# A change to a kernel

A Trainium2 kernel in Tile. Each change is traced through the code before it is run; then its result is given, and at the end why.

## The inputs

From the reference program:

~~~python
D_MODEL = 1024
BATCH = 1
SEQ = 1024
DEPTH = 2
LRU_WIDTH = D_MODEL
LRU_BLOCKS = 8
LRU_BLOCK = LRU_WIDTH // LRU_BLOCKS
CONV_WIDTH = 4
LRU_C = 8.0
HEAD_DIM = 64
N_Q_HEADS = D_MODEL // HEAD_DIM
N_KV_HEADS = 2
GQA_GROUP = N_Q_HEADS // N_KV_HEADS
ATTN_WIDTH = N_Q_HEADS * HEAD_DIM
KV_WIDTH = N_KV_HEADS * HEAD_DIM
WINDOW = 128
REL_BUCKETS = 32
REL_MAX_DIST = 128
CHUNK = 128
GMLP_WIDTH = 2 * D_MODEL
GMLP_GROUPS = 8
GMLP_GROUP_DIM = GMLP_WIDTH // GMLP_GROUPS
EPS = 1e-6
N_EVEN = (DEPTH + 1) // 2
N_ODD = DEPTH // 2
IN_A_SPLITS = (LRU_WIDTH, LRU_WIDTH, ATTN_WIDTH, KV_WIDTH, KV_WIDTH, ATTN_WIDTH)
IN_A_WIDTH = sum(IN_A_SPLITS)
OUT_A_WIDTH = LRU_WIDTH + ATTN_WIDTH
IN_C_WIDTH = 3 * GMLP_WIDTH
kernel_name = "hybrid_rglru_swa_sink_chunked_gmlp"
~~~

The reference program's inputs, by name, type and shape:

~~~text
x: float32 [1, 1024, 1024]
norm_a: float32 [1, 1024]
w_in_a: float32 [1, 1024, 4352]
conv_w: float32 [1, 4, 1024]
conv_b: float32 [1, 1024]
gate_a_w: float32 [1, 8, 128, 128]
gate_a_b: float32 [1, 1024]
gate_x_w: float32 [1, 8, 128, 128]
gate_x_b: float32 [1, 1024]
lru_lambda: float32 [1, 1024]
q_norm_g: float32 [1, 64]
k_norm_g: float32 [1, 64]
sinks: float32 [1, 16]
w_out_a: float32 [1, 2048, 1024]
rel_bias: float32 [32, 16]
norm_c: float32 [1, 1024]
w_in_c: float32 [1, 1024, 6144]
ln_v_g: float32 [1, 2048]
ln_v_b: float32 [1, 2048]
spatial_w: float32 [1, 8, 128, 128]
spatial_b: float32 [1, 8, 128]
w_out_c: float32 [1, 2048, 1024]
~~~

## The kernel

This version passes the check below. Parts that the changes do not touch are left out, as marked.

~~~python
import math
from contextlib import ExitStack
import numpy as np
import concourse.bass as bass
import concourse.tile as tile
from concourse import mybir
from concourse.masks import make_identity
from concourse._compat import with_exitstack
F32 = mybir.dt.float32
F32R = mybir.dt.float32r
AF = mybir.ActivationFunctionType
ALU = mybir.AluOpType
AX = mybir.AxisListType
ET = mybir.EngineType
P = 128
S = 1024
D = 1024
# ... lines 18 to 43 left out
def trunk_kernel(
    ctx, tc, x, norm_a, w_in_a, conv_w, conv_b, gate_a_w, gate_a_b, gate_x_w, gate_x_b,
    lru_lambda, q_norm_g, k_norm_g, sinks, w_out_a, rel_bias, norm_c, w_in_c, ln_v_g,
    ln_v_b, spatial_w, spatial_b, w_out_c, onehot, out,
):
    nc = tc.nc
    ctx.enter_context(tc.manual_schedule(engines={ET.PE}))
    w_in_a, w_out_a, w_in_c, w_out_c = w_in_a[0], w_out_a[0], w_in_c[0], w_out_c[0]
    x, out = x[0], out[0]
    const = ctx.enter_context(tc.tile_pool(name="const", bufs=1))
    big = ctx.enter_context(tc.tile_pool(name="big", bufs=16))
    wpool = ctx.enter_context(tc.tile_pool(name="wpool", bufs=5))
    rawpool = ctx.enter_context(tc.tile_pool(name="rawpool", bufs=2))
    ps = ctx.enter_context(tc.tile_pool(name="ps", bufs=8, space=bass.MemoryType.PSUM))
    dram = ctx.enter_context(tc.tile_pool(name="dram", bufs=1, space=bass.MemoryType.DRAM))
    def bank(name):
        return ps.tile([P, 512], F32, tag="p", name=name)
    def big_tile(dt, name):
        return big.tile([P, 2048], dt, tag="m", name=name)
    specs = []
    index = {}
    def add_spec(key, src):
        index[key] = len(specs)
        specs.append(src)
    def cols_k4(w, kh, c0):
        return w[kh * 512:(kh + 1) * 512, c0:c0 + 256].rearrange("(k p) c -> p k c", p=P)
    def cols_k8(w, c0):
        return w[:, c0:c0 + P].rearrange("(k p) c -> p k c", p=P)
    def cols_k2(w, r0, c0):
        return w[r0:r0 + 256, c0:c0 + 512].rearrange("(k p) c -> p k c", p=P)
    for kh in range(2):
        add_spec(("kv", kh), cols_k4(w_in_a, kh, C_K))
# ... lines 76 to 91 left out
            raws[j] = rawpool.tile([P, specs[j].shape[1], specs[j].shape[2]], F32, tag="raw", name=f"raw{j}")
            nc.sync.dma_start(out=raws[j], in_=specs[j])
    def load_weights(i, prefetch=True):
        for j in range(len(wtiles), min(i, last_spec[0]) + 1):
            fetch_weights(j)
            hi = wpool.tile(list(raws[j].shape), F32R, tag="wh", name=f"wh{j}")
# ... lines 98 to 100 left out
            wtiles.append((hi, lo))
# ... lines 102 to 107 left out
    def mm3(acc, lh, ll, rh, rl, first, last, shared=False):
        nc.tensor.matmul(acc, lhsT=lh, rhs=rh, start=first, stop=False, skip_group_check=shared)
        nc.tensor.matmul(acc, lhsT=lh, rhs=rl, start=False, stop=False, skip_group_check=shared)
        nc.tensor.matmul(acc, lhsT=ll, rhs=rh, start=False, stop=last, skip_group_check=shared)
# ... lines 112 to 119 left out
    def power_rsqrt(dst, mean, width, name):
        m = small.tile([P, width], F32, tag="rsq", name=name)
        nc.vector.tensor_scalar(out=m, in0=mean[0], scalar1=mean[1], scalar2=EPS, op0=ALU.mult, op1=ALU.add)
        nc.gpsimd.tensor_tensor(out=dst, in0=m, in1=half_neg[:, :width], op=ALU.pow)
    small = ctx.enter_context(tc.tile_pool(name="small", bufs=4))
    def norm_rs(xt, t, pool):
        xs = pool.tile([P, D], F32, tag="x4k", name=f"nxs{t}", bufs=3)
        ss = small.tile([P, 1], F32, tag="nss", name=f"nss{t}")
        nc.scalar.activation(out=xs, in_=xt, func=AF.Square, accum_out=ss)
        rs = small.tile([P, 1], F32, tag="nrs", name=f"nrs{t}")
        power_rsqrt(rs, (ss, 1.0 / D), 1, f"nm{t}")
        return xs, rs
    def norm_mul(xt, xs, rs, gain, parts=1):
        n = D // parts
        for i in range(parts):
            sl = slice(i * n, (i + 1) * n)
            nc.vector.scalar_tensor_tensor(out=xs[:, sl], in0=xt[:, sl], scalar=rs, in1=gain[:, sl],
                                           op0=ALU.mult, op1=ALU.mult)
    def h_tiles(tag):
        return [[[big_tile(F32R, f"{tag}{part}{i}{j}").rearrange("p (k s) -> p k s", k=4) for j in range(2)]
# ... lines 140 to 142 left out
    def norm_transpose(xs, name, hh, hl, t):
        for i in range(2):
            pt = bank(f"pt{name}_{i}")
            for k in range(4):
                nc.tensor.transpose(pt[:, k * P:(k + 1) * P], xs[:, (4 * i + k) * P:(4 * i + k + 1) * P], ident)
# ... lines 148 to 154 left out
        wh, wl = weight(*key)
# ... lines 156 to 169 left out
    pre = p0.enter_context(tc.tile_pool(name="pre", bufs=1, reuse_waits="tile"))
    xps = {}
    def load_x(t):
        if t % 2 == 0:
            xps[t // 2] = big_tile(F32, f"xp{t // 2}").rearrange("p (t c) -> p t c", t=2)
# ... lines 175 to 189 left out
    kt = [big_tile(F32R, f"kt{h}").rearrange("p (r s) -> p r s", r=2) for h in range(NKV)]
    v_tiles = [big_tile(F32R, f"vt{i}")[:, :1536].rearrange("p (b h c) -> p b h c", b=4, h=NKV) for i in range(2)]
    def kv_pass(t, w_part, h_part, first, last):
        if first:
            kst[t] = bank(f"pk{t}")
        hs = (hh, hl)[h_part]
        for kh in range(2):
            w = weight("kv", kh)[w_part]
            for k in range(4):
                kk = kh * 4 + k
                nc.tensor.matmul(kst[t][:, :256], lhsT=h_at(hs, kk, t * P, P), rhs=w[:, k, :],
                                 start=first and kk == 0, stop=last and kk == 7)
    def kv_raw(t):
        kraw = pre.tile([P, 256], F32, tag="kraw", name=f"kraw{t}", bufs=2)
# ... lines 204 to 207 left out
        sq = pre.tile([P, P], F32, tag="ksq", name=f"ksq{t}", bufs=2)
        nc.vector.tensor_tensor(out=sq, in0=kraw[:, :P], in1=kraw[:, :P], op=ALU.mult)
        ss = small.tile([P, 2], F32, tag="kss", name=f"kss{t}")
        nc.vector.tensor_reduce(out=ss, in_=sq.rearrange("p (h d) -> p h d", d=HD), axis=AX.X, op=ALU.add)
# ... lines 212 to 215 left out
    def k_norm(t):
        kraw, rs = kst[t]
        kn = pre.tile([P, 2, HD], F32, tag="kn", name=f"kn{t}", bufs=2)
# ... lines 219 to 221 left out
        ks_h = pre.tile([P, 2, 2, HD], F32R, tag="ks_h", name=f"ks_h{t}", bufs=2)
        ks_l = pre.tile([P, 2, 2, HD], F32R, tag="ks_l", name=f"ks_l{t}", bufs=2)
# ... lines 224 to 226 left out
    def k_transpose(t, ks_h, ks_l):
        pt = bank(f"pkt{t}")
        for h in range(2):
            for r, ks in enumerate((ks_h, ks_l)):
# ... lines 231 to 235 left out
    def col(r0, n):
        return cols[:, r0 + n:r0 + n + 1]
# ... lines 238 to 241 left out
    def load_consts():
# ... lines 243 to 245 left out
        for r0, src in ((R_CONV_B, conv_b), (R_GAB, gate_a_b), (R_GXB, gate_x_b), (R_LAM, lru_lambda)):
            nc.sync.dma_start(out=rows[r0:r0 + 8, :], in_=src[0].rearrange("(k p) -> k p", p=P))
# ... lines 248 to 259 left out
    yb = [None] * 4
    def gb_step(c, f, half, khalf):
        if yb[c] is None:
            yb[c] = big_tile(F32, f"yb{c}").rearrange("p (f s) -> p f s", f=2)
        if khalf == 0:
            gb_acc[0] = bank(f"gb{c}_{f}_{half}")
        acc = gb_acc[0]
        proj_stationary_w(acc, ("gb", 2 * c + f), hh, hl, half * 512, khalf * 4, khalf * 4 + 4)
        return (yb[c][:, f, half * 512:(half + 1) * 512], acc) if khalf == 1 else None
    def gb_silu(c):
        nc.scalar.activation(out=yb[c], in_=yb[c], func=AF.Silu)
    def gb_part(c, f, half):
        for kh in range(2):
            evac = gb_step(c, f, half, kh)
        nc.scalar.copy(out=evac[0], in_=evac[1])
    def decay_consts():
        lam = cols[:, R_LAM:R_LAM + 8]
        sp = [const.tile([P, 8], F32, name=f"sp{i}") for i in range(5)]
        tt, stt, tsc = nc.vector.tensor_tensor, nc.vector.scalar_tensor_tensor, nc.vector.tensor_scalar
        tsc(out=sp[0], in0=lam, scalar1=-1.0, scalar2=None, op0=ALU.mult)
        tt(out=sp[1], in0=sp[0], in1=lam, op=ALU.max)
        nc.vector.memset(sp[2], math.exp(-1.0))
        nc.gpsimd.tensor_tensor(out=sp[2], in0=sp[2], in1=sp[1], op=ALU.pow)
        tsc(out=sp[3], in0=sp[2], scalar1=2.0, scalar2=None, op0=ALU.add)
        nc.vector.reciprocal(out=sp[3], in_=sp[3])
        tt(out=sp[2], in0=sp[2], in1=sp[3], op=ALU.mult)
        tt(out=sp[3], in0=sp[2], in1=sp[2], op=ALU.mult)
        tsc(out=sp[4], in0=sp[3], scalar1=1.0 / 17.0, scalar2=None, op0=ALU.mult)
        for i in range(15, 1, -2):
            stt(out=sp[4], in0=sp[4], scalar=1.0 / i, in1=sp[3], op0=ALU.add, op1=ALU.mult)
        stt(out=sp[4], in0=sp[4], scalar=1.0, in1=sp[2], op0=ALU.add, op1=ALU.mult)
        tsc(out=sp[0], in0=sp[0], scalar1=0.0, scalar2=None, op0=ALU.max)
        stt(out=sp[4], in0=sp[4], scalar=2.0, in1=sp[0], op0=ALU.mult, op1=ALU.add)
        tsc(out=c_full, in0=sp[4], scalar1=-8.0, scalar2=None, op0=ALU.mult)
        tsc(out=c_half, in0=sp[4], scalar1=-4.0, scalar2=None, op0=ALU.mult)
# ... lines 295 to 298 left out
    def mul_next(t):
        if t < NT:
            norm_mul(xts[t], *xsr[t], gain_a, parts=2 if t < 2 else 1)
# ... lines 302 to 352 left out
    at = p1.enter_context(tc.tile_pool(name="at", bufs=2, reuse_waits="tile"))
    units = [(c, b) for c in range(4) for b in range(NT)]
    state = [dict() for _ in units]
# ... lines 356 to 365 left out
    def q_step(hc, j):
        c, half = divmod(hc, 2)
        p, kh = divmod(j, 2)
        if kh == 0:
            q_state["acc"] = bank(f"pq{hc}_{p}")
        proj_stationary_w(q_state["acc"], ("q", c, p), hh, hl, half * 512, kh * 4, kh * 4 + 4)
        return kh == 1
    def q_parts(hc, p):
# ... lines 374 to 379 left out
        sq = at.tile([P, 4, P], F32, tag="sq", name=f"sq{hc}_{p}", bufs=1)
# ... lines 381 to 387 left out
    def q_stats(hc, p, sq):
        acc = bank(f"st{hc}_{p}")
        for b in range(4):
            nc.tensor.matmul(acc[:, 2 * b:2 * b + 2], lhsT=sq[:, b, :], rhs=pair_ones, start=True, stop=True)
        m = small.tile([P, 8], F32, tag="qm", name=f"qm{hc}_{p}", bufs=2)
        rs = small.tile([P, 8], F32, tag="qrs", name=f"qrs{hc}_{p}", bufs=5)
        rms = small.tile([P, 8], F32, tag="qrms", name=f"qrms{hc}_{p}", bufs=5)
        nc.vector.tensor_scalar(out=m, in0=acc[:, :8], scalar1=1.0 / HD, scalar2=EPS, op0=ALU.mult, op1=ALU.add)
        nc.gpsimd.tensor_tensor(out=rs, in0=m, in1=half_neg, op=ALU.pow)
        nc.gpsimd.tensor_tensor(out=rms, in0=m, in1=rs, op=ALU.mult)
        q_state[hc][1].append((rs, rms))
# ... lines 399 to 407 left out
    def att_s(u):
        c, b = units[u]
        st = state[u]
        kv = c // 2
        e, k0 = st["e"], st["k0"]
# ... lines 413 to 418 left out
        for hp in range(2):
            acc = bank(f"ps{u}_{hp}")
# ... lines 421 to 426 left out
            for j in range(2):
                h = 2 * hp + j
                nc.vector.tensor_tensor_reduce(
                    out=e[:, h, k0:256], in0=acc[:, j * 256:j * 256 + kw], in1=e[:, h, k0:256],
                    scale=rs[:, 2 * (b % 4) + j:2 * (b % 4) + j + 1],
                    scalar=sink_bc[:, 4 * c + h:4 * c + h + 1], op0=ALU.add, op1=ALU.max,
# ... lines 433 to 436 left out
        nc.vector.tensor_tensor(out=es, in0=sink_bc[:, 4 * c:4 * c + 4], in1=nm, op=ALU.add)
        st["nm"], st["sums"], st["es"] = nm, sums, es
    def att_exp(u):
        st = state[u]
        e = st["e"][:, :, st["k0"]:256]
        for h in range(4):
            nc.scalar.activation(out=e[:, h], in_=e[:, h], func=AF.Exp,
                                 bias=st["nm"][:, h:h + 1], accum_out=st["sums"][:, h:h + 1])
        nc.scalar.activation(out=st["es"], in_=st["es"], func=AF.Exp)
    def att_scale(u):
        st = state[u]
        e = st["e"][:, :, st["k0"]:256]
        den = small.tile([P, 4], F32, tag="den", name=f"den{u}")
        nc.vector.tensor_tensor(out=den, in0=st["sums"], in1=st["es"], op=ALU.add)
# ... lines 451 to 453 left out
    def att_pt(u):
        c, b = units[u]
        st = state[u]
        st["ph"], st["pl"] = [None, None], [None, None]
        for half in range(0 if b else 1, 2):
            pt = bank(f"ppt{u}_{half}")
            for h in range(4):
                nc.tensor.transpose(pt[:, h * P:(h + 1) * P], st["e"][:, h, half * P:(half + 1) * P], ident)
            ph = at.tile([P, 2, 2, P], F32R, tag=f"ph{half}", name=f"ph{u}_{half}", bufs=1)
            pl = at.tile([P, 2, 2, P], F32R, tag=f"pl{half}", name=f"pl{u}_{half}", bufs=1)
# ... lines 464 to 466 left out
            st["ph"][half], st["pl"][half] = ph, pl
    def att_pv(u):
        c, b = units[u]
        st = state[u]
# ... lines 471 to 473 left out
        for par in range(2):
            o = acc[:, par * 256:(par + 1) * 256]
            for n, half in enumerate(halves):
                blk = b - 1 + half
                vt = v_tiles[blk // 4][:, blk % 4, kv, par * HD:par * HD + P]
                ph = st["ph"][half][:, par].rearrange("p j s -> p (j s)")
                pl = st["pl"][half][:, par].rearrange("p j s -> p (j s)")
# ... lines 481 to 485 left out
        st["acc"], st["ot"] = acc, ot
    def att_out(u):
        c, b = units[u]
        acc, ot = state[u]["acc"], state[u]["ot"]
        nc.vector.tensor_tensor(out=ot[0:HD, :], in0=acc[0:HD, 0:256], in1=ot[0:HD, :], op=ALU.add)
        nc.vector.tensor_tensor(out=ot[HD:P, :], in0=acc[HD:P, 256:512], in1=ot[HD:P, :], op=ALU.add)
        y = yb[c][:, :, b * P:(b + 1) * P]
# ... lines 493 to 496 left out
    def mix_a_part(n, kind, half, khalf):
        if khalf == 0:
            mix_acc[n, kind, half] = bank(f"{kind}{n}_{half}")
        proj_stationary_w(mix_acc[n, kind, half], (kind, n), hh, hl, half * 512, khalf * 4, khalf * 4 + 4)
    def mix_a_product(n, kind):
        for half in range(2):
            for kh in range(2):
                mix_a_part(n, kind, half, kh)
    def mix_a_first(b):
        if b == 0:
            za0[0] = big_tile(F32, "za0").rearrange("p (i s) -> p i s", i=2)
        i, half, kh = b // 4, (b // 2) % 2, b % 2
        mix_a_part(0, ("za", "ga")[i], half, kh)
        return (za0[0][:, i, half * 512:(half + 1) * 512], mix_acc[0, ("za", "ga")[i], half]) if kh else None
# ... lines 511 to 521 left out
    for t in range(NU + 2):
        c, b = divmod(t, NT)
# ... lines 524 to 541 left out
            evac = gb_step(c + 1, b // 4, (b // 2) % 2, b % 2) if c < 3 else mix_a_first(b)
        else:
            for kh in range(2):
                mix_a_part(1, "ga", t - NU, kh)
        if 1 <= t <= NU:
            att_scale(t - 1)
        if new and b in SPLIT_STEPS:
            load_weights(SPLIT_STEPS[b] + 4 * c)
        if q_done:
            q_stats(hc, j // 2, q_parts(hc, j // 2))
        if evac:
            nc.scalar.copy(out=evac[0], in_=evac[1])
        if t >= 2:
            att_pv(t - 2)
        if new:
            att_s(t)
        if t >= 2:
            att_out(t - 2)
    manual.__exit__(None, None, None)
    p1.close()
    def load_x1(src, tiles):
        for i in range(len(tiles), len(tiles) + 2):
            xt = big_tile(F32, "x1").rearrange("p (t c) -> p t c", t=2)
            nc.sync.dma_start(out=xt, in_=src[i * 256:(i + 1) * 256, :].rearrange("(t p) c -> p t c", p=P))
            tiles.append(xt)
    def split_a(hi, lo, src):
        hi, lo = [part.rearrange("p (k s) -> p k s", k=2) for part in (hi, lo)]
        nc.scalar.copy(out=hi, in_=src)
        nc.vector.tensor_tensor(out=lo, in0=src, in1=hi.bitcast(F32), op=ALU.subtract)
        return hi, lo
    def split_b(src, name):
        hi = wpool.tile([P, 2, 512], F32R, tag="wh", name=f"wh_{name}")
        lo = wpool.tile([P, 2, 512], F32R, tag="wl", name=f"wl_{name}")
        nc.scalar.copy(out=hi, in_=src)
        nc.vector.tensor_tensor(out=lo, in0=src, in1=hi.bitcast(F32), op=ALU.subtract)
        return hi, lo
    def load_quarter(alloc, w, r0, nh):
        ts = []
        for j in range(2):
            ts.append(alloc(j))
            nc.sync.dma_start(out=ts[j], in_=cols_k2(w, r0 + 256 * j, nh * 512))
        return ts
    def raw_quarter(w, r0, nh, name):
        return load_quarter(lambda j: rawpool.tile([P, 2, 512], F32, tag="raw", name=f"{name}{j}"), w, r0, nh)
    def winograd(acc_tiles, pool_of, w, parts, b11, b21, first_a, done, after):
# ... lines 587 to 649 stand in the diff
                    pa.append(first_a)
                else:
                    parts_tile = big_tile(F32R, f"wa{s}_{j}")
                    pa.append(split_a(parts_tile[:, :1024], parts_tile[:, 1024:], src_a[j]))
                pb.append(split_b(src_b[j], f"w{s}_{j}"))
            return pa, pb
# ... lines 656 to 671 stand in the diff
                [(j, m) for j in range(2) for m in range(4)]
            for j, m in order:
# ... lines 674 to 686 stand in the diff
    ahead[0] = 4
    ya = [None] * 4
    p3 = ExitStack()
    ma = p3.enter_context(tc.tile_pool(name="ma", bufs=1, reuse_waits="tile"))
    def mix_a_conv(n):
        if n == 0:
            z = za0[0][:, 0, :]
        else:
            z = ma.tile([P, S], F32, tag="z", name=f"z{n}")
            for h in range(2):
                nc.scalar.copy(out=z[:, h * 512:(h + 1) * 512], in_=mix_acc[n, "za", h])
        xa = ma.tile([P, S], F32, tag="xa", name=f"xa{n}", bufs=2)
        nc.scalar.activation(out=xa, in_=z, func=AF.Identity, scale=col(R_CONV_W + 24, n), bias=col(R_CONV_B, n))
        for d in range(1, 4):
            nc.vector.scalar_tensor_tensor(out=xa[:, d:], in0=z[:, :S - d], scalar=col(R_CONV_W + 8 * (3 - d), n),
                                           in1=xa[:, d:], op0=ALU.mult, op1=ALU.add)
        return xa
    def mix_a_split(n, xa):
        xh = ma.tile([P, S], F32R, tag="xh", name=f"xh{n}")
        xl = ma.tile([P, S], F32R, tag="xl", name=f"xl{n}")
        nc.scalar.copy(out=xh, in_=xa)
        nc.vector.tensor_tensor(out=xl, in0=xa, in1=xh.bitcast(F32), op=ALU.subtract)
        return xa, xh, xl
    def mix_a_silu(n):
        sg = ma.tile([P, S], F32, tag="sg", name=f"sg{n}")
        if n % 2 == 0:
            ya[n // 2] = big_tile(F32, f"ya{n // 2}").rearrange("p (f s) -> p f s", f=2)
        y = ya[n // 2][:, n % 2, :]
        for h in range(2):
            sl = slice(h * 512, (h + 1) * 512)
            ga = mix_acc[n, "ga", h] if n else za0[0][:, 1, sl]
            nc.scalar.activation(out=sg[:, sl], in_=ga, func=AF.Sigmoid)
            nc.vector.tensor_tensor(out=y[:, sl], in0=ga, in1=sg[:, sl], op=ALU.mult)
        return y
    def mix_a_gates(n, xa, xh, xl):
        gr = ma.tile([P, 2, P], F32, tag="gr", name=f"gr{n}")
        nc.sync.dma_start(out=gr[:, 0, :], in_=gate_a_w[0, n])
        nc.sync.dma_start(out=gr[:, 1, :], in_=gate_x_w[0, n])
        gh = ma.tile([P, 2, P], F32R, tag="gh", name=f"gh{n}")
        gl = ma.tile([P, 2, P], F32R, tag="gl", name=f"gl{n}")
        nc.scalar.copy(out=gh, in_=gr)
        nc.vector.tensor_tensor(out=gl, in0=gr, in1=gh.bitcast(F32), op=ALU.subtract)
        r = ma.tile([P, S], F32, tag="r", name=f"r{n}", bufs=2)
        it = ma.tile([P, S], F32, tag="it", name=f"it{n}")
        for j, (dst, brow) in enumerate(((r, R_GAB), (it, R_GXB))):
            for h in range(2):
                sl = slice(h * 512, (h + 1) * 512)
                acc = bank(f"gt{n}_{j}_{h}")
                mm3(acc, gh[:, j, :], gl[:, j, :], xh[:, sl], xl[:, sl], True, True)
                nc.scalar.activation(out=dst[:, sl], in_=acc, func=AF.Sigmoid, bias=col(brow, n))
        return r, it, xa
    def mix_a_scan(n, r, it, xa):
# ... lines 739 to 741 left out
        nc.vector.scalar_tensor_tensor(out=em, in0=r, scalar=1.0, in1=em, op0=ALU.add, op1=ALU.mult)
        nc.gpsimd.tensor_tensor(out=it, in0=it, in1=xa, op=ALU.mult)
        nc.vector.scalar_tensor_tensor(out=r, in0=em, scalar=2.0, in1=em, op0=ALU.add, op1=ALU.mult)
        nc.scalar.activation(out=r, in_=r, func=AF.Sqrt, scale=-1.0)
        nc.vector.tensor_scalar(out=em, in0=em, scalar1=1.0, scalar2=None, op0=ALU.add)
        nc.vector.tensor_tensor(out=it, in0=it, in1=r, op=ALU.mult)
        nc.vector.tensor_tensor_scan(out=r, data0=em, data1=it, initial=0.0, op0=ALU.mult, op1=ALU.add)
# ... lines 749 to 756 left out
    ys = [mix_a_silu(0)]
    conv = mix_a_conv(1)
    manual.__exit__(None, None, None)
    ys.append(mix_a_silu(1))
    gates = mix_a_gates(0, *split)
    split = mix_a_split(1, conv)
    mix_a_out(ys[0], mix_a_scan(0, *gates))
# ... lines 764 to 767 left out
    mix_a_out(ys[1], mix_a_scan(1, *gates))
# ... lines 769 to 783 left out
    b11 = raw_quarter(w_out_a, 1024, 0, "rawa")
    first = split_a(ma.tile([P, S], F32R, tag="xh", name="first_a0"), ma.tile([P, S], F32R, tag="xl", name="first_a1"),
                    yb[0][:, :, 0:512])
    mix_a_product(7, "ga")
    mix_a_out(mix_a_silu(7), r)
    p3.close()
    p4 = ExitStack()
    late = {"po": p4.enter_context(tc.tile_pool(name="po", bufs=1, reuse_waits="tile"))}
    h1h, h1l = [[None] * 2 for _ in range(2)], [[None] * 2 for _ in range(2)]
    st_all = const.tile([P, NT, 8, 6], F32, name="st_all")
    def v_stats(t, g, src):
        for i in range(2):
            nc.vector.bn_stats(out=st_all[:, t, g + i, :], in_=src[:, i * 256:(i + 1) * 256])
    def v_tile(t):
        acc = bank(f"v0_{t}")
        for k in range(8):
            wh, wl = weight("v", k // 2)
            mm3(acc, h_at(h1h, k, t * P, P), h_at(h1l, k, t * P, P), wh[:, k % 2, :], wl[:, k % 2, :],
                k == 0, k == 7)
        vst = late["vp"].tile([P, 1024], F32, tag="vst", name=f"vst{t}", bufs=4)[:, :512]
        nc.scalar.copy(out=vst, in_=acc)
        v_stats(t, 0, acc)
        nc.sync.dma_start(out=vdram[0:2, :, t, :].rearrange("g p c -> p g c"),
                          in_=vst.rearrange("p (g c) -> p g c", g=2))
    def x1_row(t):
        return x1[t // 2][:, t % 2, :]
    def norm_c_transpose(t):
        for hs, part in ((h1h, "h"), (h1l, "l")):
            for i in range(2):
                if hs[i][t // 4] is None:
                    hs[i][t // 4] = big_tile(F32R, f"g{part}{i}{t // 4}").rearrange("p (k s) -> p k s", k=4)
        norm_transpose(x1_row(t), f"c{t}", h1h, h1l, t)
    def x1_done(t, nh, dst):
        if nh == 1 - t // 4:
            xt = x1_row(t)
            nc.sync.dma_start(out=x1dram[t * P:(t + 1) * P, :], in_=xt)
            _, rs = norm_rs(xt, f"c{t}", late["po"])
            norm_mul(xt, xt, rs, late["gain_c"])
    def out_a_after(s, j, m):
        if s == 0 and j == 0 and m == 0:
            load_x1(x, x1)
        if s == 7 and (j, m) == (0, 0):
            late["gain_c"] = late["po"].tile([P, D], F32, tag="gain_c", name="gain_c")
            nc.sync.dma_start(out=late["gain_c"], in_=rows_bc(norm_c[0], D))
        if s == 12 and j == 1 and m in (1, 3):
            norm_c_transpose(m // 2)
        if s == 13 and j == 1 and m in (0, 1):
            norm_c_transpose(2 + m)
    b21_tile = big_tile(F32, "b21").rearrange("p (j k s) -> p j k s", j=2, k=2)
# ... lines 833 to 839 stand in the diff
    late["vp"] = p5.enter_context(tc.tile_pool(name="vp", bufs=1, reuse_waits="tile"))
    for t in range(4):
        v_tile(t)
        norm_c_transpose(4 + t)
    (b11, b12), (b21, b22) = [[(h1h[i][j], h1l[i][j]) for j in range(2)] for i in range(2)]
    tsum = [[big_tile(F32R, f"t{i}{part}").rearrange("p (k s) -> p k s", k=4) for part in "hl"] for i in range(4)]
    whole = {}
    def token_sum(i):
        if i == 0:
            tiles = [late["vp"].tile([P, 2, 512], F32, tag=f"vsum{j}", name=f"t0w{j}") for j in range(2)]
            whole[0] = [tiles[k // 2][:, k % 2, :] for k in range(4)]
        elif i == 1:
            whole[1] = [late["vp"].tile([P, 512], F32, tag="sum", name=f"t1w{k}", bufs=4) for k in range(4)]
        p, q = ((b12, b11), (b22, 0), (b22, b12), (b21, 1))[i]
        for k in range(4):
            eng = nc.vector if k % 2 == 0 else nc.gpsimd
            dst = whole[i % 2][k]
            ph, pl = [part[:, k, :].bitcast(F32) for part in p]
            if i % 2 == 0:
                qh, ql = [part[:, k, :].bitcast(F32) for part in q]
                eng.tensor_tensor(out=dst, in0=ph, in1=qh, op=ALU.subtract)
                eng.tensor_tensor(out=dst, in0=dst, in1=pl, op=ALU.add)
                eng.tensor_tensor(out=dst, in0=dst, in1=ql, op=ALU.subtract)
            else:
                eng.tensor_tensor(out=dst, in0=pl, in1=whole[q][k], op=ALU.subtract)
                eng.tensor_tensor(out=dst, in0=dst, in1=ph, op=ALU.add)
    def token_sum_split(i):
        for k in range(4):
            hi, lo = [part[:, k, :] for part in tsum[i]]
            nc.scalar.copy(out=hi, in_=whole[i % 2][k])
            nc.vector.tensor_tensor(out=lo, in0=whole[i % 2][k], in1=hi.bitcast(F32), op=ALU.subtract)
    def v_operands(vc):
        raw = []
        for d in range(2):
            for kh in range(2):
                pool, tag = (late["vp"], f"raw{kh}") if d else (rawpool, "raw")
                raw.append(pool.tile([P, 4, 256], F32, tag=tag, name=f"rawv{vc}_{d}{kh}"))
                nc.sync.dma_start(out=raw[-1], in_=cols_k4(w_in_c, kh, GW + vc * 512 + d * 256))
        a11, a12, a21, a22 = raw
        sums, ops = [], []
        def make(i):
            if i == 2:
                sums.extend(late["vp"].tile([P, 4, 256], F32, tag=f"vsum{j}", name=f"vs{vc}_{j}") for j in range(2))
                nc.gpsimd.tensor_tensor(out=sums[0], in0=a21, in1=a22, op=ALU.add)
                nc.gpsimd.tensor_tensor(out=sums[1], in0=sums[0], in1=a11, op=ALU.subtract)
            elif i == 4:
                nc.gpsimd.tensor_tensor(out=a11, in0=a11, in1=a21, op=ALU.subtract)
            elif i == 5:
                nc.gpsimd.tensor_tensor(out=a12, in0=a12, in1=sums[1], op=ALU.subtract)
            src = [a11, a12, *sums[::-1], a11, a12, a22][i] if i > 1 else raw[i]
            hi = wpool.tile([P, 4, 256], F32R, tag="wh", name=f"whv{vc}_{i}")
            lo = wpool.tile([P, 4, 256], F32R, tag="wl", name=f"wlv{vc}_{i}")
            nc.scalar.copy(out=hi, in_=src)
            nc.vector.tensor_tensor(out=lo, in0=src, in1=hi.bitcast(F32), op=ALU.subtract)
            ops.append((hi, lo))
# ... lines 895 to 904 left out
    bops = {"b11": b11, "b21": b21, "b22": b22, "t1": tsum[0], "t2": tsum[1], "t3": tsum[2], "t4": tsum[3]}
    plan = [(0, False, "b11"), (1, False, "b21"), (0, True, "t2"), (2, False, "t1"), (0, True, "t3"), (2, True, "b22"),
            (0, True, "t4")]
    def run(steps):
        for f, *args in steps:
            f(*args)
    def v_chunk(vc, ops, steps):
        sets = [[bank(f"v{vc}_{j}_{i}") for i in range(2)] for j in range(3)]
        vs = [late["vp"].tile([P, 1024], F32, tag="vst", name=f"vst{vc}_{j}", bufs=4) for j in range(4)]
        for i, (j, adds, bop) in enumerate(plan):
            (ah, al), (bh, bl) = ops[i], bops[bop]
            for m in range(4):
                acc = sets[j][m // 2][:, (m % 2) * 256:(m % 2 + 1) * 256]
                for k in range(4):
                    tok = slice(m * P, (m + 1) * P)
                    mm3(acc, bh[:, k, tok], bl[:, k, tok], ah[:, k, :], al[:, k, :], not adds and k == 0 and m % 2 == 0, k == 3,
                        shared=True)
            first = i in (0, 2, 3)
            q = {0: 0, 1: 0, 2: 1, 3: 3, 4: 3, 5: 1, 6: 2}[i]
            for h in range(2):
                dst = vs[q][:, h * 512:(h + 1) * 512]
                if first or i == 6:
                    nc.scalar.copy(out=dst, in_=sets[j][h])
                else:
                    nc.vector.tensor_tensor(out=dst, in0=sets[j][h], in1=dst, op=ALU.add)
            if not first:
                d, th = divmod(q, 2)
# ... lines 932 to 935 left out
            run(steps.get(i, []))
    def group_operands(kind, g):
        c0 = (2 * GW if kind == "g" else 0) + g * 256
        raw = []
        for kh in range(2):
            raw.append(rawpool.tile([P, 4, 256], F32, tag="raw", name=f"raw{kind}{g}_{kh}"))
            nc.sync.dma_start(out=raw[kh], in_=w_in_c[kh * 512:(kh + 1) * 512, c0:c0 + 256].rearrange("(k p) c -> p k c", p=P))
        (a11, a12), (a21, a22) = [[raw[kh][:, :, d * P:(d + 1) * P] for kh in range(2)] for d in range(2)]
        sums = []
        ops = []
        def add_up(i):
            sums.append(late["vp"].tile([P, 4, P], F32, tag="sum", name=f"s{i}{kind}{g}", bufs=4))
            p, q, op = ((a21, a22, ALU.add), (sums[0], a11, ALU.subtract), (a11, a21, ALU.subtract),
                        (a12, sums[1 % len(sums)], ALU.subtract))[i]
            nc.gpsimd.tensor_tensor(out=sums[i], in0=p, in1=q, op=op)
        def split(i):
            srcs = (a11, a12) if i == 0 else (a22,) if i == 3 else (sums[1], sums[0]) if i == 1 else sums[2:]
            hi = wpool.tile([P, 2, 4, P], F32R, tag="wh", name=f"wh{kind}{g}_{i}")
            lo = wpool.tile([P, 2, 4, P], F32R, tag="wl", name=f"wl{kind}{g}_{i}")
            for j, src in enumerate(srcs):
                nc.scalar.copy(out=hi[:, j], in_=src)
                nc.vector.tensor_tensor(out=lo[:, j], in0=src, in1=hi[:, j].bitcast(F32), op=ALU.subtract)
                ops.append((hi[:, j], lo[:, j]))
# ... lines 959 to 967 left out
    for vc in range(1, 4):
        steps = {0: [(make, 5)], 1: [(make, 6)]}
        v_chunk_steps = {}
        def load_next():
            if vc < 3:
                v_chunk_steps["next"] = v_operands(vc + 1)
            else:
                following.extend(group_operands(*order[0]))
                for i, part in {0: 2, 1: 2, 2: 3, 3: 3, 5: 5, 6: 6}.items():
                    steps.setdefault(part, []).extend(following[1].get(i, []))
# ... lines 978 to 980 left out
        steps[1].append((load_next,))
# ... lines 982 to 984 left out
        if vc == 1:
            steps[2].append((token_sum, 3))
            steps[3].append((token_sum_split, 3))
# ... lines 988 to 994 left out
    gp = late["vp"] = p5.enter_context(tc.tile_pool(name="gp", bufs=1, reuse_waits="tile"))
# ... lines 996 to 1000 left out
    def group_prep(g):
        v = big_tile(F32, f"vg{g}").rearrange("p (t c) -> p t c", t=NT)
# ... lines 1003 to 1005 left out
        sb = gp.tile([P, P], F32, tag="sb", name=f"sb{g}", bufs=2)
# ... lines 1007 to 1022 left out
    def group_norm(t, v, lng, lnb, vh, vl):
# ... lines 1024 to 1026 left out
        nc.vector.scalar_tensor_tensor(out=vv, in0=vv, scalar=rstd[:, t:t + 1], in1=lnb,
                                       op0=ALU.mult, op1=ALU.add)
        nc.scalar.copy(out=vh[:, t, :], in_=vv)
        nc.gpsimd.tensor_tensor(out=vl[:, t, :], in0=vv, in1=vh[:, t, :].bitcast(F32), op=ALU.subtract)
    def group_product(kind, g, ops, done, steps):
        accs = [bank(f"{kind}{g}_{i}") for i in range(3)]
        for i, (j, adds, bop) in enumerate(plan):
            acc = accs[j]
            (ah, al), (bh, bl) = ops[i], bops[bop]
            for k in range(4):
                mm3(acc, ah[:, k, :], al[:, k, :], bh[:, k, :], bl[:, k, :], not adds and k == 0, k == 3, shared=True)
            done(i, acc)
            run(steps.get(i, []))
    def group_gate(g, ops, steps):
        sg = big_tile(F32, f"sg{g}").rearrange("p (d h s) -> p d h s", d=2, h=2)
        c11, c12, c21, c22 = [sg[:, d, h, :] for d in range(2) for h in range(2)]
        def done(i, acc):
            if i in (0, 2, 3):
                nc.scalar.copy(out={0: c11, 2: c12, 3: c22}[i], in_=acc)
            elif i == 6:
                nc.scalar.activation(out=c21, in_=acc, func=AF.Silu)
            else:
                c = {1: c11, 4: c22, 5: c12}[i]
                nc.vector.tensor_tensor(out=c, in0=acc, in1=c, op=ALU.add)
                nc.scalar.activation(out=c, in_=c, func=AF.Silu)
        group_product("g", g, ops, done, steps)
        return sg
    def group_u(g, ops, sg, steps):
        us = [gp.tile([P, 512], F32, tag="ug", name=f"ug{g}_{i}", bufs=4) for i in range(4)]
        c11, c12, c21, c22 = us
        gates = [sg[:, d, h, :] for d in range(2) for h in range(2)]
        def done(i, acc):
            if i in (0, 2, 3):
                nc.scalar.copy(out={0: c11, 2: c12, 3: c22}[i], in_=acc)
            elif i == 6:
                nc.vector.tensor_tensor(out=c21, in0=acc, in1=gates[2], op=ALU.mult)
            else:
                j = {1: 0, 4: 3, 5: 1}[i]
                nc.vector.tensor_tensor(out=us[j], in0=acc, in1=us[j], op=ALU.add)
                nc.gpsimd.tensor_tensor(out=us[j], in0=us[j], in1=gates[j], op=ALU.mult)
        group_product("u", g, ops, done, steps)
        return us
    def group_spatial(g, d, half, ug, vhl, w2, sb):
        vh, vl = vhl
        y = gp.tile([P, 4, P], F32, tag="yt", name=f"yt{g}_{d}_{half}", bufs=2)
        avs, yys = [], []
        for i in range(2):
            acc = bank(f"s{g}_{d}_{half}_{i}")
            for j in range(2):
                ch = half * 4 + i * 2 + j
                o = acc[:, j * 256:(j + 1) * 256]
                nc.tensor.matmul(o, lhsT=vh[:, ch, d * P:(d + 1) * P], rhs=w2, start=True, stop=False)
                nc.tensor.matmul(o, lhsT=vl[:, ch, d * P:(d + 1) * P], rhs=w2, start=False, stop=True)
            avs.append(acc.rearrange("p (c r t) -> p r c t", c=2, r=2))
            yys.append(y[:, 2 * i:2 * i + 2, :])
        for av, yy in zip(avs, yys):
            nc.vector.tensor_tensor(out=yy, in0=av[:, 0], in1=bc(sb, 1, 2), op=ALU.add)
        for av, yy in zip(avs, yys):
# ... lines 1085 to 1093 stand in the diff
        nxt, steps = following
        if kind == "g":
            v, lng, lnb, sb, ws = group_prep(g)
            w2 = []
            for i, args in enumerate(spatial):
                steps.setdefault(i, []).insert(i > 0, (group_spatial, *args))
            steps.setdefault(4, []).append((group_mask, ws))
            steps[5].append((lambda: w2.append(group_ws(g, ws)),))
            sg = group_gate(g, ops, steps)
        else:
            vh = gp.tile([P, NT, 256], F32R, tag="vh", name=f"vh{g}")
            vl = gp.tile([P, NT, 256], F32R, tag="vl", name=f"vl{g}")
            for i in range(8):
                steps.setdefault(i // 2 if g == 7 else min(i, 6), []).append((group_norm, i, v, lng, lnb, vh, vl))
            us = group_u(g, ops, sg, steps)
            spatial = [(g, d, half, us[2 * d + half], (vh, vl), w2[0], sb)
                       for d, half in ((0, 0), (0, 1), (1, 1), (1, 0))]
        ops = nxt
        following = group_operands(*order[n + 2]) if n + 2 < len(order) else (None, {})
    load_y(0)
    for args in spatial:
        group_spatial(*args)
    manual.__exit__(None, None, None)
    b11 = raw_quarter(w_out_c, 0, 0, "rawc")
    load_y(1)
    first_tile = big_tile(F32R, "first_c")
# ... lines 1120 to 1127 stand in the diff
    sp = ctx.enter_context(tc.tile_pool(name="sp", bufs=1, reuse_waits="tile"))
    def store(t, n, dst):
        nc.sync.dma_start(out=out[t * P:(t + 1) * P, n * 512:(n + 1) * 512], in_=dst)
# ... lines 1131 to 1141 stand in the diff
    for i in range(NDIST + 1):
        dist = 255 - i
        if 0 <= dist < window:
            if dist < max_exact:
                b = dist
            else:
                b = min(max_exact + int(math.log(dist / max_exact) / math.log(max_dist / max_exact)
                                        * (buckets - max_exact)), buckets - 1)
        else:
            b = buckets
        oh[b, i] = 1.0
    return oh
_INS = ['x', 'norm_a', 'w_in_a', 'conv_w', 'conv_b', 'gate_a_w', 'gate_a_b', 'gate_x_w', 'gate_x_b',
        'lru_lambda', 'q_norm_g', 'k_norm_g', 'sinks', 'w_out_a', 'rel_bias', 'norm_c', 'w_in_c', 'ln_v_g',
        'ln_v_b', 'spatial_w', 'spatial_b', 'w_out_c']
_OUTS = [((1, 1024, 1024), 'float32')]
def kernel(**inputs):
    import numpy as _np
    import concourse.bacc as _bacc
    import concourse.tile as _tile
    from concourse import mybir as _mybir
    from concourse.bass_utils import run_bass_kernel_spmd as _run
    nc = _bacc.Bacc("TRN2", target_bir_lowering=False, num_devices=1, dynamic_dma_scratch_size=1024)
    arrays, args = {}, []
    given = {name: _np.ascontiguousarray(inputs[name]) for name in _INS}
    given["onehot"] = distance_onehot()
    for name, a in given.items():
        arrays[f"in_{name}_dram"] = a
        args.append(nc.dram_tensor(f"in_{name}_dram", a.shape, _mybir.dt.from_np(a.dtype), kind="ExternalInput").ap())
    for i, (shape, dtype) in enumerate(_OUTS):
        dt = _mybir.dt.from_np(_np.dtype(dtype))
        args.append(nc.dram_tensor(f"out_{i}_dram", shape, dt, kind="ExternalOutput").ap())
    with _tile.TileContext(nc, schedule_with_timeline_sim=True) as tc:
        trunk_kernel(tc, *args)
    r = _run(nc, [arrays], core_ids=[0])
    got = tuple(r.results[0][f"out_{i}_dram"] for i in range(len(_OUTS)))
    return got[0]
~~~

## The check

Each version is built for the chip and then run in the instruction-level simulator with its race detector on. The run must end, and the outputs must be finite and agree with the reference within bounds. A version can fail by a data race, a semaphore race, a deadlock, NaN or inf, wrong values, a read of memory that it has not written, or a refusal by the build. The simulator fills memory that was never written with NaN and refuses most reads of bytes that still belong to an earlier tile. Tile gives a tile its slot at its first write; tiles of one tag take their slots in the order in which the code first writes them, while other ready work may be reordered; a deadlock over slots is found when the kernel is built.

## Change 1, to the kernel above

~~~diff
--- before.py
+++ after.py
@@ -587,63 +587,58 @@
         sub, add = ALU.subtract, ALU.add
         plan = [(0, False, (0, 0)), (1, False, (0, 0)), (1, False, (1, 1)), (0, True, (0, 1)), (1, True, (0, 1)),
                 (0, True, (1, 1)), (0, True, (1, 0))]
-        bs = [{"b11": b11, "b21": b21}] + [{} for _ in parts[1:]]
-        xs = [None] * len(parts)
-        def load_b(n, name):
-            if n == len(parts) or name in bs[n]:
-                return
-            kh, nh = int(name[1]) - 1, int(name[2]) - 1
-            r0 = parts[n][0] + kh * 512
-            if n and name == "b12":
-                bs[n][name] = raw_quarter(w, r0, nh, f"{name}_{n}_")
-            else:
-                bs[n][name] = load_quarter(lambda j: pool_of().tile([P, 2, 512], F32, tag="braw",
-                                                                    name=f"{name}_{n}_{j}", bufs=6), w, r0, nh)
+        turns = [(i, n) for i in range(3) for n in range(2)] + [(i, n) for n in range(2) for i in (3, 4)] + \
+            [(i, n) for i in (5, 6) for n in range(2)]
+        needs = [["b11"], ["b21"], ["b12"], ["b22"], [], ["b12", "b22"], ["b21"]]
+        t = [b11, None]
+        b = {(0, "b11"): b11, (0, "b21"): b21}
+        xs = {}
+        loaded = [0]
+        def load_b(s):
+            while loaded[0] <= min(s, len(turns) - 1):
+                i, n = turns[loaded[0]]
+                for name in needs[i]:
+                    if i < 2 and n == 0:
+                        continue
+                    kh, nh = int(name[1]) - 1, int(name[2]) - 1
+                    tag, bufs = ("t1", 2) if i == 0 else ("braw", 4)
+                    b[n, name] = load_quarter(
+                        lambda j: pool_of().tile([P, 2, 512], F32, tag=tag, name=f"{name}_{i}{n}_{j}", bufs=bufs),
+                        w, parts[n][0] + kh * 512, nh)
+                loaded[0] += 1
         def combine(eng, dst, p, q, op):
             for j in range(2):
                 eng.tensor_tensor(out=dst[j], in0=p[j], in1=q[j], op=op)
-        def sources(n, i):
-            ys = parts[n][1]
-            (a11, a12), (a21, a22) = [[[ys[2 * kh + j][:, :, i * 512:(i + 1) * 512] for j in range(2)]
-                                       for kh in range(2)] for i in range(2)]
-            t = bs[n]["b11"]
-            eb = nc.gpsimd if i == 5 else nc.vector
+        def sources(i, n):
+            (a11, a21), (a12, a22) = [[[parts[n][1](2 * kh + j)[:, :, h * 512:(h + 1) * 512] for j in range(2)]
+                                       if i > 1 or kh == i else None for h in range(2)] for kh in range(2)]
+            pool, vector = nc.gpsimd, nc.vector
             if i == 0:
-                return a11, t
+                t[n] = b[n, "b11"]
+                return a11, t[n]
             if i == 1:
-                load_b(n, "b21")
-                return a12, bs[n]["b21"]
+                return a12, b[n, "b21"]
             if i == 2:
-                if n == 0:
-                    st = big_tile(F32, "sa0").rearrange("p (j k s) -> p j k s", j=2, k=2)
-                    xs[n] = [st[:, j] for j in range(2)]
-                else:
-                    xs[n] = [pool_of().tile([P, 2, 512], F32, tag="x4k", name=f"sa{n}_{j}", bufs=3)
-                             for j in range(2)]
-                load_b(n, "b12")
-                load_b(n, "b22")
-                combine(nc.gpsimd, xs[n], a21, a22, add)
-                combine(eb, t, bs[n]["b12"], t, sub)
-                return xs[n], t
+                xs[n] = [pool_of().tile([P, 2, 512], F32, tag="x4k", name=f"sa{n}_{j}", bufs=3) for j in range(2)]
+                combine(pool, xs[n], a21, a22, add)
+                combine(vector, t[n], b[n, "b12"], t[n], sub)
+                return xs[n], t[n]
             if i == 3:
-                combine(nc.gpsimd, xs[n], xs[n], a11, sub)
-                combine(eb, t, bs[n]["b22"], t, sub)
-                return xs[n], t
+                combine(pool, a21, a11, a21, sub)
+                combine(pool, a11, xs[n], a11, sub)
+                combine(vector, t[n], b[n, "b22"], t[n], sub)
+                return a11, t[n]
             if i == 4:
-                combine(nc.gpsimd, xs[n], a12, xs[n], sub)
-                return xs[n], bs[n]["b22"]
+                combine(pool, a12, a12, a11, sub)
+                return a12, b[n, "b22"]
             if i == 5:
-                combine(nc.gpsimd, a21, a11, a21, sub)
-                combine(eb, bs[n]["b12"], bs[n]["b22"], bs[n]["b12"], sub)
-                load_b(n + 1, "b11")
-                return a21, bs[n]["b12"]
-            load_b(n, "b21")
-            combine(eb, t, bs[n]["b21"], t, sub)
-            load_b(n + 1, "b21")
-            return a22, t
+                combine(vector, b[n, "b12"], b[n, "b22"], b[n, "b12"], sub)
+                return a21, b[n, "b12"]
+            combine(vector, t[n], b[n, "b21"], t[n], sub)
+            return a22, t[n]
         def operands(s):
-            n, i = divmod(s, 7)
-            src_a, src_b = sources(n, i)
+            load_b(s + 1)
+            src_a, src_b = sources(*turns[s])
             pa, pb = [], []
             for j in range(2):
                 if s == 0 and j == 0:
@@ -656,16 +651,13 @@
         sets = {}
         manual = tc.manual_schedule(engines={ET.Pool, ET.SP})
         manual.__enter__()
-        load_b(0, "b12")
-        load_b(0, "b22")
         ops = operands(0)
-        count = 7 * len(parts)
-        for s in range(count):
-            n, i = divmod(s, 7)
+        count = len(turns)
+        for s, (i, n) in enumerate(turns):
             nxt = operands(s + 1) if s + 1 < count else None
             pa, pb = ops
             bank_set, adds, (ih, nh) = plan[i]
-            if not adds:
+            if not adds and n == 0:
                 sets[bank_set] = [bank(f"m{s}_{m}") for m in range(4)]
             accs = sets[bank_set]
             order = [(j, m) for m in range(4) for j in range(2)] if s == count - 1 else \
@@ -674,13 +666,13 @@
                 for k in range(2):
                     sl = slice(m * P, (m + 1) * P)
                     mm3(accs[m], pa[j][0][:, k, sl], pa[j][1][:, k, sl], pb[j][0][:, k, :], pb[j][1][:, k, :],
-                        not adds and j == 0 and k == 0, j == 1 and k == 1, shared=True)
-                if j == 1:
-                    t = 4 * ih + m
-                    dst = acc_tiles[t // 2][:, t % 2, nh * 512:(nh + 1) * 512]
+                        not adds and n == 0 and j == 0 and k == 0, n == 1 and j == 1 and k == 1, shared=True)
+                if j == 1 and n == 1:
+                    tok = 4 * ih + m
+                    dst = acc_tiles[tok // 2][:, tok % 2, nh * 512:(nh + 1) * 512]
                     nc.vector.tensor_tensor(out=dst, in0=accs[m], in1=dst, op=add)
-                    if n == len(parts) - 1 and i in (1, 4, 5, 6):
-                        done(t, nh, dst)
+                    if i in (1, 4, 5, 6):
+                        done(tok, nh, dst)
                 after(s, j, m)
             ops = nxt
         manual.__exit__(None, None, None)
@@ -833,7 +825,8 @@
     b21 = load_quarter(lambda j: b21_tile[:, j], w_out_a, 1536, 0)
     x1 = []
     load_x1(x, x1)
-    winograd(x1, lambda: late["po"], w_out_a, [(1024, yb), (0, ya)], b11, b21, first, x1_done, out_a_after)
+    winograd(x1, lambda: late["po"], w_out_a, [(1024, yb.__getitem__), (0, ya.__getitem__)], b11, b21, first, x1_done,
+             out_a_after)
     last_spec[0] = len(specs) - 1
     p4.close()
     p5 = ExitStack()
@@ -1085,9 +1078,9 @@
             nc.vector.tensor_tensor(out=yy, in0=av[:, 1], in1=yy, op=ALU.add)
         nc.gpsimd.tensor_tensor(out=ug, in0=y.rearrange("p c t -> p (c t)"), in1=ug, op=ALU.mult)
         nc.sync.dma_start(out=ydram[g, :, d, half * 512:(half + 1) * 512], in_=ug)
-    yg = []
+    yg = {}
     def load_y(g):
-        yg.append(big_tile(F32, f"yg{g}").rearrange("p (f s) -> p f s", f=2))
+        yg[g] = big_tile(F32, f"yg{g}").rearrange("p (f s) -> p f s", f=2)
         nc.sync.dma_start(out=yg[g], in_=ydram[g])
     spatial = []
     for n, (kind, g) in enumerate(order):
@@ -1120,8 +1113,8 @@
     first = split_a(first_tile[:, :1024], first_tile[:, 1024:], yg[0][:, :, 0:512])
     b21_tile = big_tile(F32, "b21c").rearrange("p (j k s) -> p j k s", j=2, k=2)
     b21 = load_quarter(lambda j: b21_tile[:, j], w_out_c, 512, 0)
-    load_y(2)
-    load_y(3)
+    for g in (4, 5, 2, 3):
+        load_y(g)
     x2 = []
     load_x1(x1dram, x2)
     p5.close()
@@ -1131,11 +1124,9 @@
     def out_c_after(s, j, m):
         if s == 0 and j == 0 and m == 0:
             load_x1(x1dram, x2)
-        if s == 1 and j == 0:
-            load_y(4 + m)
-            yg_late.append(yg[4 + m])
-    yg_late = []
-    winograd(x2, lambda: sp, w_out_c, [(0, yg[0:4]), (1024, yg_late)], b11, b21, first, store, out_c_after)
+        if s == 0 and j == 0 and m in (1, 2):
+            load_y(5 + m)
+    winograd(x2, lambda: sp, w_out_c, [(0, yg.__getitem__), (1024, lambda g: yg[4 + g])], b11, b21, first, store, out_c_after)
 def distance_onehot():
     max_exact, buckets, max_dist, window = 16, 32, 128, 128
     oh = np.zeros((33, NDIST + 1), np.float32)
~~~

### Trace

1. The diff, hunk by hunk.
 - `winograd` head: replaces the per-part order by `turns`. `needs`, `t`, `b`, `xs` and `loaded` replace `bs`. Tags touched include `t1` (2), `braw` (6 to 4) and `x4k` (3).
 - `sources`: drops the big tile `sa0`. Both parts' `xs[n]` now come from `x4k`, and the sums partly land in `a11` and `a12`.
 - `operands`: calls `load_b(s + 1)` before `sources`.
 - Main loop: banks are allocated only at `n == 0`, both parts accumulate in PSUM, and evacuation happens at `n == 1`.
 - Call sites: index functions; `yg` becomes a dict; `load_y` runs for 4, 5, 2, 3, then 6 and 7 at s=0.

2. `turns` by hand. s0 (0,0), s1 (0,1), s2 (1,0), s3 (1,1), s4 (2,0), s5 (2,1), s6 (3,0), s7 (4,0), s8 (3,1), s9 (4,1), s10 (5,0), s11 (5,1), s12 (6,0), s13 (6,1). That is 14 turns, as `7 * len(parts)` gave.

3. Weight loads. s1 takes `b11` of part 1 in `t1`: two tiles, two slots. In `braw`, pairs follow in this order: s3 b21/1, s4 b12/0, s5 b12/1, s6 b22/0, s8 b22/1, s10 b12/0 and b22/0, s11 b12/1 and b22/1, s12 b21/0, s13 b21/1. Four slots hold two pairs.
 Question: can a load that is issued one turn ahead block for ever? In operands(4), b12/1 replaces b21/1, whose last reader is the split of operands(3), on ScalarE and VectorE. In operands(9), b22/0 waits for b22/1, whose last reader is the split of the same turn (4,1). That split needs no SP load behind the waiting one. In operands(10), b12/1 and b22/1 wait for the combine and split of (5,0), whose two inputs were loaded earlier on SP. These loads wait, but close no cycle.

4. Names in `b`. `b[1,"b22"]` is read at (3,1) and (4,1), operands 8 and 9, and is rebound in operands(10). `b[0,"b22"]` is read in operands 6 and 7, and rebound in operands(9). `b[0,"b21"]` is read at operands(2), and rebound in operands(11). Every read finds the intended tile.

5. Algebra. Turn 2 forms xs = a21 + a22. Turn 3 sets a21 = a11 - a21, then a11 = xs - a11, and returns the latter. Turn 4 gives a12 - a11, equal to the old a12 - xs. Turn 5 uses the stored a21. These are the old seven operands, so no value changes. The splits of the old a11 and a12 precede the overwrites in program order, so Tile tracks them.

6. PSUM. `sets[bank_set] = [bank(...)]` runs at s0, s2 and s4, four banks each, from eight. Set 0 is live through turn 6 and set 1 is renewed at s4, after s3 evacuates its predecessor. The start flag `not adds and n == 0 and j == 0 and k == 0` clears each full bank once; the later matmuls add. The Trainium skill's PSUM page says that a matmul without `first_mm` adds where the bit is set, so part 1 adds onto part 0. For set 0, turn 3 adds onto the turn 0 value, as before. Closed.

7. `yg`. At i=0 the expression `if i > 1 or kh == i` asks only for kh=0: `yg[4]` and `yg[5]` for part 1, both loaded before the call. At (1,1), operands(3), which runs inside the s=2 trip, it asks for 6 and 7, loaded by `after` at s=0 with m=1 and m=2. The keys exist.

8. `x4k`. The line is `xs[n] = [pool_of().tile([P, 2, 512], F32, tag="x4k", name=f"sa{n}_{j}", bufs=3) for j in range(2)]`. Both n now use it, so there are four tiles for three slots.
 - operands(4), turn (2,0): `combine(pool, xs[n], a21, a22, add)` writes sa0_0 and sa0_1. Two slots are taken.
 - operands(5), turn (2,1): the same line writes sa1_0, which takes the third slot, then sa1_1, which needs a fourth.
 - operands(6), turn (3,0): `combine(pool, a11, xs[n], a11, sub)` reads sa0_0 and sa0_1. These are the last reads of xs[0].

9. Question: can sa0_0 or sa0_1 be released before sa1_1 is first written? A release depends on all accessors, and those include the reads of operands(6). They are on `nc.gpsimd`. The write of sa1_1 is also on `nc.gpsimd`, and stands earlier in the code.

10. Question: may GpSimd run the operands(6) reads ahead of that write? The region is under `tc.manual_schedule(engines={ET.Pool, ET.SP})`, entered before `ops = operands(0)`. Pool is named there, and its stream is therefore kept in the order of the code; the GpSimd queue itself is FIFO as the PSUM page states. So Pool stands at sa1_1's add, which waits for sa0, whose last readers stand behind it on Pool. Nothing else frees a slot: sa1_0 has its later accessor in turn (3,1), also behind. In the `po` pool, `norm_rs` also uses `x4k`, but only from `x1_done`, later still.

11. Did the old code meet this? There part 0 lived in `sa0`, a big tile, and only part 1 used two of the three `x4k` slots. The removal of `sa0` and the interleaving of the parts create the overlap together. In `winograd` for `out_c`, the pool `sp` has the same `bufs=3`, so the same cycle stands there.

12. Remaining places. `done` fires at n == 1 for i in 1, 4, 5, 6, each the final add to its quadrant. `gain_c` loads at s=7, and its first use is after s=9. The transposes at s=12 and s=13 follow s=9. `t[0]` keeps the two `raw` slots until operands(12), and no printed load takes `raw` inside the region. No other fault is seen.

13. Weighing. The `x4k` cycle needs four live tiles in three slots with the freeing reads behind the blocked write on one ordered engine. It does not depend on timing, and a deadlock over slots is found as the kernel is built, so it comes before any numerical check. What remains uncertain is only how strictly the manual schedule holds Pool to code order. The forecast is a deadlock at the second tile of `sa1` in the out_a call.

Verdict before the run: it deadlocks (chance of passing: 12 in 100).

### Result

The version deadlocked.

~~~text
DeadlockException: Deadlock detected!
Tile raw34_6677 (needed by I-6678, InstDMACopy from kernel.py::93) is waiting for a slot of tag 'raw' of pool 'rawpool' (bufs=2); all of that tag's slots are held by rawa0_5466, rawa1_5468.
Tile sa1_1_5850 (needed by I-5852, InstTensorTensor from kernel.py::611) is waiting for a slot of tag 'x4k' of pool 'po' (bufs=3); all of that tag's slots are held by sa0_0_5773, sa0_1_5774, sa1_0_5849.
Tile wh_w8_0_6070 (needed by I-6072, InstTensorCopy from kernel.py::575) is waiting for a slot of tag 'wh' of pool 'wpool' (bufs=5); all of that tag's slots are held by wh_w5_1_5865, wh_w6_0_5930, wh_w6_1_5937, wh_w7_0_6002, wh_w7_1_6009.
Tile b22_50_0_6135 (needed by I-6136, InstDMACopy from kernel.py::582) is waiting for a slot of tag 'braw' of pool 'po' (bufs=4); all of that tag's slots are held by b12_50_0_6131, b12_50_1_6133, b22_31_0_5993, b22_31_1_5995.
If the tiles on a line above must be live at the same time, raise bufs= for their tag or give some of them another tag.
  line 1165, in kernel: with _tile.TileContext(nc, schedule_with_timeline_sim=True) as tc:
~~~

## Trying a fix

Steps 8 to 10 found it: `sa1_1_5850` wants a fourth `x4k` slot in `po` with `bufs=3`. Part 0's sums need separate storage. Restoring only the big tile `sa0` serves both calls without enlarging `po` or `sp`; `b21_tile`, last read in turn (1,0), releases a big slot.

~~~diff
--- before.py
+++ after.py
@@ -620,5 +620,9 @@
                 return a12, b[n, "b21"]
             if i == 2:
-                xs[n] = [pool_of().tile([P, 2, 512], F32, tag="x4k", name=f"sa{n}_{j}", bufs=3) for j in range(2)]
+                if n == 0:
+                    st = big_tile(F32, "sa0").rearrange("p (j k s) -> p j k s", j=2, k=2)
+                    xs[n] = [st[:, j] for j in range(2)]
+                else:
+                    xs[n] = [pool_of().tile([P, 2, 512], F32, tag="x4k", name=f"sa{n}_{j}", bufs=3) for j in range(2)]
                 combine(pool, xs[n], a21, a22, add)
                 combine(vector, t[n], b[n, "b12"], t[n], sub)
~~~

Both `sa1` tiles now fit in `x4k`. The risk moves to the 16 big slots: four accumulator tiles, eight y tiles and `sa0` leave three for the `wa` tiles once `b21_tile` is released. Each wait there ends with matmuls of an earlier turn, which need no later Pool or SP work. The SBUF total is unchanged. A fault hidden by the deadlock, in the in-place sums or the weight loads, remains possible, but none shows in the printed code. Chance of passing: 82 in 100.

The patched version passed the check.

The pass bears out the `x4k` cycle that the message reports in `po`, and shows that the big slots suffice in both calls; the patched version was not run on a chip. The patch cures the fault, but gives up one part of the change: `sa0` takes a big slot again.

Two wordings overreach. "need separate storage": a fourth slot would also meet the count. "Each wait there ends with matmuls": `b21_tile`'s slot is freed by splits on ScalarE and VectorE.

## Why change 1 failed

A tile's slot is released only after all its accessors, a rule that comes from Tile; a write on an engine held to code order cannot wait for a read that stands behind it there. Before the change, part 0's sums lay in a big tile and took no `x4k` slot. The message's other lines were consequences: they went with the one patch.

On a chip. The build stops while the instructions are being ordered, so no program exists and nothing reaches a chip.

The trace in hindsight. The forecast of a deadlock was right, and steps 8 to 10 decided it. Step 10 rested on a reading of `manual_schedule` that no printed line spells out, and step 13 kept it as its doubt; the deadlock fits that reading. Step 12 puts the first use of `gain_c` after s=9; `x1_done` uses it within the s=9 trip, which is still after the load at s=7. Step 11's second cycle, in the `sp` pool for out_c, was not run, because the build stopped in `po`; the patched version changes the same shared function, so it has no such cycle there.

To carry over. When a change lets more tiles of one tag be live at once, count them at each first write. Where they exceed the slots, check that no accessor of the tile to be freed stands behind that write on an engine held to code order, or waits for something that does.
